# A change to a kernel

A Trainium2 kernel in raw Bass. Each change is traced through the code before it is run; then its result is given, and at the end why.

## The inputs

From the reference program:

~~~python
D_MODEL = 1024
BATCH = 1
SEQ = 256
DEPTH = 1
RET_WIDTH = D_MODEL
RET_HEADS = 8
RET_HEAD_DIM = RET_WIDTH // RET_HEADS
RET_CHUNK = 128
ROPE_BASE = 10000.0
LRU_WIDTH = D_MODEL
LRU_BLOCKS = 8
LRU_BLOCK_DIM = LRU_WIDTH // LRU_BLOCKS
LRU_C = 8.0
CONV_WIDTH = 4
MIX_WIDTH = RET_WIDTH + LRU_WIDTH
IN_SPLITS = (RET_WIDTH, 2 * RET_WIDTH, 3 * RET_WIDTH, 4 * RET_WIDTH, 4 * RET_WIDTH + LRU_WIDTH)
IN_WIDTH = 4 * RET_WIDTH + 2 * LRU_WIDTH
NORM_EPS = 1e-6
D_MIX = D_MODEL
HEAD_DIM = 64
ATTN_WIDTH = D_MIX // 2
CONV_WIDTH_2 = D_MIX // 4
POOL_WIDTH = D_MIX - ATTN_WIDTH - CONV_WIDTH_2
N_ATTN_HEADS = ATTN_WIDTH // HEAD_DIM
POOL_WINDOWS = (2, 4, 8, 16)
N_POOL_GROUPS = len(POOL_WINDOWS)
POOL_GROUP = POOL_WIDTH // N_POOL_GROUPS
CONV_K = 3
MOBA_BLOCK = 256
MOBA_TOP_K = 3
NUM_BUCKETS = 32
MAX_DISTANCE = 1024
D_FF = ((8 * D_MODEL // 3 + 255) // 256) * 256
IN_COLS = 3 * ATTN_WIDTH + 3 * CONV_WIDTH_2 + POOL_WIDTH
DEEPNORM_ALPHA = (2.0 * DEPTH) ** 0.25
def setup_inputs(seed=0):
    out = dict(first_inputs(seed))
    for name, value in second_inputs(seed + 1).items():
        if name != "x":
            out[name + "_2"] = value
    for name, value in third_inputs(seed + 2).items():
        if name != "x":
            out[name + "_3"] = value
    return out
def setup_inputs(seed=0):
    import zlib
    import numpy as np
    out = dict(_drawn_inputs(seed))
    spreads = {}
    factors = {'conv_b': 3.721,
     'gate_a_b': 8.0,
     'gate_x_b': 8.0,
     'mem_norm_3': 8.0,
     'ffn1_norm_3': 5.315,
     'xattn_norm_3': 8.0,
     'ffn2_norm_3': 5.523,
     'rwkv_w1_3': 8.0,
     'rwkv_w2_3': 8.0,
     'rwkv_a0_3': 6.872,
     'rwkv_k_k_3': 8.0,
     'rwkv_k_a_3': 5.341,
     'rwkv_ln_w_3': 6.423,
     'rwkv_ln_b_3': 8.0,
     'gmlp_v_norm_3': 33.467,
     'gmlp_b_s_3': 5.336}
    for name, (base, spread) in spreads.items():
        noise = np.random.default_rng([zlib.crc32(name.encode()), seed]).standard_normal(out[name].shape)
        drawn = base * np.exp(spread * noise) if base else spread * noise
        out[name] = __import__('jax').numpy.asarray(drawn.astype(out[name].dtype))
    for name, factor in factors.items():
        out[name] = (out[name] * factor).astype(out[name].dtype)
    return out
~~~

## The kernel

This version passes the check below. Parts that the changes do not touch are left out, as marked.

~~~python
import math
from contextlib import ExitStack
import numpy as np
import concourse.bass as bass
from concourse import mybir
F32 = mybir.dt.float32
ALU = mybir.AluOpType
ACT = mybir.ActivationFunctionType
AX = mybir.AxisListType
P = 128
T = 256
C = 1024
KB = C // P
# ... lines 14 to 19 left out
def plan():
# ... lines 21 to 30 left out
    unit, bank, out = 0, 0, {}
    for name, np_, nd in stages:
        out[name] = (unit, bank)
        unit, bank = unit + np_ + nd, bank + np_
# ... lines 35 to 51 left out
def constants():
# ... lines 53 to 58 left out
    half = (i[:, None] // 64 == i[None, :] // 64)
# ... lines 60 to 62 left out
    inv = (f(10000.0) ** (-np.arange(0, P, 2, dtype=f) / f(P))).astype(f)
# ... lines 64 to 97 left out
LEVELS = (1, 2, 4, 8, 16, 32)
# ... lines 99 to 128 left out
class Ctx:
    def __init__(self, nc, ctx, io):
        self.nc, self.io = nc, io
        self.S = Sems(nc, ctx)
# ... lines 133 to 157 left out
        self.ps = ctx.enter_context(nc.psum_tensor("ps", [P, 8, 512], F32))
    def p(self, name, j=0, n=1):
        return self.par[:, PCOL[name] + j:PCOL[name] + j + n]
    def c(self, name):
        a, b = CCOL[name]
        return self.con[:, a:b]
# ... lines 164 to 172 left out
    def bank(self, q):
# ... lines 174 to 231 left out
def d_unit(c, pe, n, x2, first, last, j=None, before_fourth=None):
# ... lines 233 to 280 left out
    mm = c.nc.tensor.matmul
# ... lines 282 to 289 left out
        ins = mm(c.ps[:, 4, T + n * P:T + n * P + P], c.small[:, 234 + n:235 + n].to_broadcast([P, P]), c.c("ident"),
                 start=True, stop=True)
# ... lines 292 to 295 left out
        mm = c.nc.tensor.matmul(c.ps[:, 4, 0:T], c.c("mean_c"), c.sq[:, b, :], start=b == 0, stop=b == 1)
# ... lines 297 to 407 left out
def prepare_weights(c, pool, name, part=slice(None)):
    S, v = c.S, c.nc.gpsimd
    i = FAST_ORDER.index(name)
    end = FAST_Z[FAST_ORDER[i + 1]] if i + 1 < len(FAST_ORDER) else len(FAST_UNIT)
    for z in range(FAST_Z[name], end)[part]:
# ... lines 413 to 419 left out
        v.tensor_tensor(s[:, 1], s[:, 0], a[0][0], ALU.subtract).then_inc(S["fw_ready"], 1)
        v.tensor_tensor(a[1][0], a[0][0], a[1][0], ALU.subtract).then_inc(S["fw_ready"], 1)
        pool.wait_ge(S["fw_ready"], 4 * z + 2)
        v.tensor_tensor(s[:, 2], a[0][1], s[:, 1], ALU.subtract).then_inc(S["fw_ready"], 1)
# ... lines 424 to 431 left out
def fast_products(c, pe, n, z, pairs, xs, ts, g, first, last, before_t=None, token_major=False,
                  before_last=None, between=None):
    mm = c.nc.tensor.matmul
# ... lines 435 to 460 left out
def fast_tensor(c, pe, name, f):
    S = c.S
# ... lines 463 to 486 left out
    for u in range(FFI):
        n, z = n0 + 2 * FFI + u, FAST_Z[name] + 2 * FFI - plain + u
        pe.wait_ge(S["fw_ready"], 4 * z + 4)
        at = 4 * u
        while at < 4 * u + 4:
# ... lines 492 to 502 left out
            at = pairs[-1] + 1
        ins.then_inc(S[f"unit_done{n % UNITS}"], 1)
def copy_first(c, act, g):
    act.wait_ge(c.S["fast_bank0"], g + 1)
    c.nc.scalar.activation(first_product(c, g), fast_bank(c, g, 0)[:, 0:P], ACT.Copy).then_inc(c.S["fast_p1"], 1)
def fast_scalar(c, act, name, f):
    S, nc = c.S, c.nc
    _, q0 = PLAN[name]
    g = FAST_G[name]
    def first(g):
# ... lines 513 to 535 left out
def fast_sum(c, dve, g, out, complete, ch):
    v, S = c.nc.vector, c.S
    two = c.ps[:, fast_base(g):fast_base(g) + 2, :].rearrange("p b n -> p (b n)")
# ... lines 539 to 546 left out
    ch.step(v.tensor_tensor(out[:, 3 * P:4 * P], two[:, 4 * P:5 * P], out[:, 2 * P:3 * P], ALU.add))
    mid = out[:, P:3 * P].rearrange("p (a t) -> p a t", a=2)
    v.tensor_tensor(mid, two.rearrange("p (a t) -> p a t", a=8)[:, 3:7:3, :], mid, ALU.add)\
        .then_inc(S["fast_read"], 1)
def spread_input(c, dve, x, xt, sem, count):
# ... lines 552 to 555 left out
    v.tensor_tensor(xt[:, 0], b[0][1], b[0][0], ALU.subtract).then_inc(sem, 1)
    v.tensor_tensor(xt[:, 1], b[1][1], b[0][1], ALU.subtract).then_inc(sem, 1)
    dve.wait_ge(sem, count + 1)
    v.tensor_tensor(xt[:, 2], b[1][1], xt[:, 0], ALU.subtract).then_inc(sem, 1)
    dve.wait_ge(sem, count + 3)
    v.tensor_tensor(xt[:, 3], b[1][0], xt[:, 2], ALU.subtract).then_inc(sem, 1)
def fast_vector(c, dve, name, f, ch):
    S, v = c.S, c.nc.vector
# ... lines 564 to 567 left out
    for i in range(FFI):
# ... lines 569 to 587 left out
        v.tensor_tensor(yt4[:, 0:2, :], y4[:, 1:4:2, :], y4[:, 0:2, :], ALU.subtract).then_inc(S["spread"], 1)
        dve.wait_ge(S["spread"], k + 2)
        v.tensor_tensor(yt4[:, 2, :], y4[:, 3, :], yt4[:, 0, :], ALU.subtract).then_inc(S["spread"], 1)
        dve.wait_ge(S["spread"], k + 3)
        v.tensor_tensor(yt4[:, 3, :], y4[:, 2, :], yt4[:, 2, :], ALU.subtract).then_inc(S["spread"], 1)
def fast_residual(c, dve, name, f, scale, gain, ch):
    S, r = c.S, RESID.index(name)
# ... lines 595 to 631 left out
def b1_scalar(c, act):
    S, nc, W = c.S, c.nc, c.work
# ... lines 634 to 637 left out
    for u in range(2, 4):
        c.wait_done(act, n0 + u)
        c.read(nc.scalar.activation(c.pad[:, 2 * u:2 * u + 2, 3:3 + T],
                                    c.bank(q0 + u).rearrange("p (m t) -> p m t", m=2), ACT.Copy), q0 + u)
    def lru_gates(n):
# ... lines 643 to 646 left out
        bank = c.ps[:, 6 + n % 2, :]
        nc.scalar.activation(tmp[:, 0, :], bank[:, 0:T], ACT.Tanh, scale=0.5,
                             bias=c.small[:, 64 + n:65 + n]).then_inc(S["b1_gate_r"], 1)
        nc.scalar.activation(tmp[:, 1, :], bank[:, T:2 * T], ACT.Tanh, scale=0.5,
# ... lines 651 to 656 left out
    for u in range(8):
        if u < 2:
            c.wait_done(act, n0 + u)
            head = c.bank(q0 + 2 + u)
# ... lines 661 to 666 left out
        nc.scalar.activation(c.hid[0:64, u % 2, :], head[64:128, :], ACT.Copy, scale=-1.0)\
            .then_inc(S["b1_half_turn"], 1)
        nc.scalar.activation(c.hid[64:128, u % 2, :], head[0:64, :], ACT.Copy)\
# ... lines 670 to 673 left out
    for u in range(4):
        copy_first(c, act, 6 + u)
        act.wait_ge(S["fast_read"], 6 + u + 1)
        nc.scalar.activation(v[:, :, u * 256:u * 256 + 256].rearrange("p t (i n) -> p i t n", i=2),
                             c.t1[:, u % 2, :].rearrange("p (i t n) -> p i t n", i=2, t=2), ACT.Copy)\
# ... lines 679 to 685 left out
    def gate(u):
# ... lines 687 to 689 left out
        nc.scalar.activation(c.th[:, u % 2, :], c.bank(qg + u), ACT.Tanh, scale=0.5)\
# ... lines 691 to 693 left out
    for p in range(5):
# ... lines 695 to 702 left out
        if p < 4:
            act.wait_ge(S["b1_o"], p + 1)
            nc.scalar.activation(c.t1[:, 0, :], c.ps[:, 6, :], ACT.Copy).then_inc(S["b1_o_read"], 1)
# ... lines 706 to 710 left out
    S, nc, W = c.S, c.nc, c.work
# ... lines 712 to 810 left out
def b1_vector(c, dve, ch):
    S, nc, W = c.S, c.nc, c.work
# ... lines 813 to 862 left out
    def rotate(u):
        q0 = PLAN["b1_q"][1] + 2
        dst = W[u // 4][:, 2 * (u % 4):2 * (u % 4) + 2, :].rearrange("p a b -> p (a b)")
        dve.wait_ge(S["b1_half_turn"], 2 * u + 2)
        c.read(v.tensor_tensor(dst, c.bank(q0 + u), c.c("cos"), ALU.mult), q0 + u)
        ch.step(v.tensor_tensor(c.t1[:, u % 2, :], c.hid[:, u % 2, :], c.c("sin"), ALU.mult))
        c.wait_read(dve, q0 + u)
        v.tensor_tensor(dst, dst, c.t1[:, u % 2, :], ALU.add).then_inc(S["b1_rotated"], 1)
# ... lines 871 to 873 left out
    def turned(u):
# ... lines 875 to 904 left out
    for u in range(2, 8):
# ... lines 906 to 908 left out
        turned(u)
# ... lines 910 to 920 left out
    def gate(u):
        dst = W[3 + u // 4][:, 2 * (u % 4):2 * (u % 4) + 2, :].rearrange("p a b -> p (a b)")
        dve.wait_ge(S["b1_gate_tanh"], u + 1)
        c.read(v.scalar_tensor_tensor(out=dst, in0=c.th[:, u % 2, :], scalar=1.0, in1=c.bank(qg + u),
                                      op0=ALU.add, op1=ALU.mult), qg + u)
    def retention_out(p):
        sl = (slice(None), slice(2 * p, 2 * p + 2), slice(None))
        dve.wait_ge(S["b1_var_read"], p + 1)
        ch.step(v.reciprocal(W[9][sl], W[9][sl]))
        dve.wait_ge(S["b1_cen_sq"], p + 1)
        c.wait_read(dve, qg + p)
        ch.step(v.scalar_tensor_tensor(out=W[0][sl], in0=W[0][sl], scalar=0.5, in1=W[9][sl],
                                       op0=ALU.mult, op1=ALU.mult))
        v.tensor_tensor(W[0][sl], W[0][sl], W[3][sl], ALU.mult).then_inc(S["b1_y"], 1)
# ... lines 935 to 942 left out
    def lru_out(p):
        sl = (slice(None), slice(2 * p, 2 * p + 2), slice(None))
        c.wait_read(dve, qg + 4 + p)
        v.scalar_tensor_tensor(out=W[7][sl], in0=W[5][sl], scalar=0.5, in1=W[4][sl],
                               op0=ALU.mult, op1=ALU.mult).then_inc(S["b1_y_lru"], 1)
    for p in range(5):
# ... lines 949 to 962 left out
        if p < 4:
            dve.wait_ge(S["b1_mean"], p + 1)
            v.tensor_tensor(W[0][:, 2 * p:2 * p + 2, :].rearrange("p a b -> p (a b)"), c.t1[:, 0, :],
                            c.ps[:, 7, :], ALU.subtract).then_inc(S["b1_cen"], 1)
# ... lines 967 to 976 left out
def at(v, step, j):
    return v if j is None else j * step + v
def ln_tensor(c, pe, k):
    S, mm = c.S, c.nc.tensor.matmul
# ... lines 981 to 1001 left out
def ln_scalar(c, act, k):
    S = c.S
# ... lines 1004 to 1011 left out
    def kept(u):
# ... lines 1013 to 1015 left out
        A(token_view(c.work[9])[:, :, u * 256:u * 256 + 256].rearrange("p t (i n) -> p i t n", i=2),
          c.hid[:, u % 2, :].rearrange("p (i t n) -> p i t n", i=2, t=2), ACT.Copy).then_inc(S["mem_v_kept"], 1)
# ... lines 1018 to 1032 left out
def ln_vector(c, dve, k, n, gain, ch):
    S, v = c.S, c.nc.vector
# ... lines 1035 to 1053 left out
    for b in range(KB):
        v.tensor_tensor(c.h[:, b, :], c.h[:, b, :], c.ps[:, 4, 0:T], ALU.subtract)\
# ... lines 1056 to 1068 left out
    def scaled(b):
        v.scalar_tensor_tensor(out=c.h[:, b, :], in0=c.h[:, b, :], scalar=c.p(gain, b), in1=ln_rstd(c),
                               op0=ALU.mult, op1=ALU.mult).then_inc(S["ln_scaled"], 1)
    def gained(b):
        dve.wait_ge(S["ln_out"], 8 + 2 * b + 2)
        gain_blocks(c, b, gain_of("ffn1_norm_3", 0), c.h)
        add_squares(c, dve, NK["l0_ffn1"], b)
# ... lines 1076 to 1087 stand in the diff
        summed(3)
    else:
        dve.wait_ge(S["late_loaded"], 32)
        gained(0)
        gained(1)
        summed(2)
# ... lines 1094 to 1097 left out
    W = c.work
# ... lines 1099 to 1102 left out
        cb, cc, cx, pin = (W[2][:, i:i + 2, :] for i in (0, 2, 4, 6))
# ... lines 1104 to 1112 left out
def b2_tensor(c, pe):
    S, nc, V, mm = c.S, c.nc, b2_views(c), c.nc.tensor.matmul
# ... lines 1115 to 1125 left out
    for s in range(11):
# ... lines 1127 to 1146 left out
        if 2 <= s < 10:
# ... lines 1148 to 1152 left out
            for k in range(3):
                ins = nc.tensor.transpose(c.ps[:, 6, k * P:k * P + P], pr[:, k * P:k * P + P], c.c("ident"))
# ... lines 1155 to 1183 left out
    name, S = "mem_k" if u < 4 else "mem_v", c.S
# ... lines 1185 to 1198 left out
def b2_scalar(c, act):
    S, nc, V = c.S, c.nc, b2_views(c)
# ... lines 1201 to 1204 left out
    for u in range(2, 6):
# ... lines 1206 to 1208 left out
        if u < 4:
            dst = (V.q if u < 2 else V.k)[:, 2 * (u % 2):2 * (u % 2) + 2, :]
            src = c.bank(q0 + u).rearrange("p (m t) -> p m t", m=2)
        else:
            dst = V.v[:, :, (u - 4) * 256:(u - 4) * 256 + 256]
            src = c.bank(q0 + u).rearrange("p (m n) -> p m n", m=2)
        c.read(nc.scalar.activation(dst, src, ACT.Copy), q0 + u)
    for s in range(11):
# ... lines 1217 to 1223 left out
        if s in B2_UNITS:
            n, q = PLAN[B2_UNITS[s]]
            dst = {1: V.pin, 3: V.cc, 5: V.cx, 8: V.cb}[s]
            c.wait_done(act, n)
            c.read(nc.scalar.activation(dst, c.bank(q).rearrange("p (m t) -> p m t", m=2), ACT.Copy), q)
        if 2 <= s < 10:
# ... lines 1230 to 1233 left out
            nc.scalar.activation(V.pt[hd % 2], c.ps[:, 6, 0:384], ACT.Copy).then_inc(S["b2_pt"], 1)
        if s >= 4 and s % 2 == 0:
            b = s // 2 - 2
            act.wait_ge(S["b2_o"], 2 * b + 2)
            nc.scalar.activation(V.mix[:, b, :], c.ps[:, 7, 256 * (b % 2):256 * (b % 2) + 256], ACT.Copy)\
# ... lines 1239 to 1242 left out
def b2_vector(c, dve, ch):
    S, nc, V = c.S, c.nc, b2_views(c)
# ... lines 1245 to 1262 left out
    def pool_mixer():
        inv = c.c("pool_inv").rearrange("p (m t) -> p m t", m=2)
        for i in range(4):
            e = 64 * (i % 2)
            ch.step(v.tensor_tensor(V.pooled[e:e + 64, i // 2, :], V.sums[i][e:e + 64, i // 2, :],
                                    inv[e:e + 64, i // 2, :], ALU.mult))
        v.tensor_tensor(V.pooled, V.pooled, V.pin, ALU.subtract).then_inc(S["b2_mixed"], 1)
# ... lines 1270 to 1317 left out
        ins = v.tensor_scalar(V.mix[:, 6 + b, :], c.ps[:, 5, b * T:b * T + T], c.p("pool_scale_2", b), None,
                              ALU.mult)
# ... lines 1320 to 1333 left out
def conv_scalar(c, act, V):
    S, nc = c.S, c.nc
    n0, q0 = PLAN["b2_ffn"]
    def tap0(i, g):
        src = (c.t1, c.hid)[g][:, i % 2, :]
        act.wait_ge(S["fast_read"], FAST_G["b2_ffn"] + 2 * i + 1 + g)
        nc.scalar.activation(conv_bank(c, g), src, ACT.Copy).then_inc(S["b2_tap0"], 1)
# ... lines 1341 to 1344 left out
    def keep(i):
        act.wait_ge(S["spread"], spread_count(0, i) + 1)
        nc.scalar.activation(conv_bank(c, 3), ffn_view(c, i)[0], ACT.Copy).then_inc(S["b2_kept"], 1)
# ... lines 1348 to 1360 left out
def conv_vector(c, dve, V, ch):
    S, v = c.S, c.nc.vector
    n0, q0 = PLAN["b2_ffn"]
    half, kept = conv_bank(c, 2), conv_bank(c, 3)
# ... lines 1365 to 1374 left out
    def hidden(i):
        dve.wait_ge(S["b2_tap"], 8 * i + 8)
        dve.wait_ge(S["b2_half"], i + 1)
        v.scalar_tensor_tensor(out=ffn_view(c, i)[0], in0=half, scalar=0.5,
                               in1=V.cv[2 + i % 2].rearrange("p m t -> p (m t)"),
                               op0=ALU.mult, op1=ALU.mult).then_inc(S["spread"], 1)
    def spread_hidden(i):
# ... lines 1382 to 1385 left out
        v.tensor_tensor(yt4[:, 0:2, :], k4[:, 1:4:2, :], y4[:, 0:2, :], ALU.subtract).then_inc(S["spread"], 1)
        dve.wait_ge(S["spread"], k + 2)
        v.tensor_tensor(yt4[:, 2, :], k4[:, 3, :], yt4[:, 0, :], ALU.subtract).then_inc(S["spread"], 1)
        dve.wait_ge(S["spread"], k + 3)
        v.tensor_tensor(yt4[:, 3, :], k4[:, 2, :], yt4[:, 2, :], ALU.subtract).then_inc(S["spread"], 1)
    for i in range(FFI):
# ... lines 1392 to 1400 left out
        v.scalar_tensor_tensor(out=half, in0=half, scalar=1.0, in1=V.cv[i % 2].rearrange("p m t -> p (m t)"),
# ... lines 1402 to 1421 left out
X_OUT, X_TURNED = (4, 7, 6, 7), (5, 6, 5, 5)
def x_spread(c, hd):
    return c.work[5][:, 2 * hd:2 * hd + 2, :].rearrange("p j t -> p (j t)")
def xattn_tensor(c, pe, i):
    S, nc, W, mm = c.S, c.nc, c.work, c.nc.tensor.matmul
# ... lines 1427 to 1442 left out
    for s in range(7):
        if s < 4:
# ... lines 1445 to 1449 left out
            for n in range(2):
                for k in range(2):
                    ins = mm(c.bank(q0 + s)[:, n * T:n * T + T], W[0][:, 2 * s + k, n * P:n * P + P],
# ... lines 1453 to 1456 left out
        if 2 <= s < 6:
            hd = s - 2
            pe.wait_ge(S["x_prob"], 4 * i + hd + 1)
            if hd >= 2:
                pe.wait_ge(S["x_pt"], 4 * i + hd)
            for k in range(2):
                for n in range(2):
                    col = (2 * k + n) * P
                    ins = nc.tensor.transpose(c.ps[:, X_TURNED[hd], col:col + P],
                                              W[2][:, 2 * hd + n, k * P:k * P + P], c.c("ident"))
            ins.then_inc(S["x_turned"], 1)
        if s >= 3:
            hd = s - 3
            pe.wait_ge(S["x_pt"], 4 * i + hd + 1)
# ... lines 1471 to 1479 left out
            ins.then_inc(S["x_o"], 1)
# ... lines 1481 to 1493 left out
def xattn_scalar(c, act, i, r):
    S, nc, W = c.S, c.nc, c.work
    if r is None:
        rms_root(c, act, NK[f"l{i}_x"])
    else:
        rms_scalar(c, act, NK[f"l{i}_x"], r)
# ... lines 1500 to 1506 stand in the diff
                nc.scalar.activation(W[2][:, 2 * s + n, :], c.bank(q0 + s)[:, n * T:n * T + T], ACT.Exp,
                                     scale=1.0 / 16, bias=c.small[:, 4 * s + n:4 * s + n + 1],
                                     accum_out=c.small[:, 32 + 4 * s + n:33 + 4 * s + n])\
# ... lines 1510 to 1523 stand in the diff
            nc.scalar.activation(W[1][:, 2 * hd:2 * hd + 2, :],
                                 c.ps[:, X_OUT[hd], :].rearrange("p (d q) -> p d q", d=2), ACT.Copy)\
                .then_inc(S["x_o_read"], 1)
    name = f"l{i}_xo"
    for b in range(4):
        copy_first(c, act, g0 + 2 + b)
        act.wait_ge(S["h_ready"], 4 * RESID.index(name) + b + 1)
        squares(c, NK[AFTER[name]], b, c.h)
def xattn_vector(c, dve, i, ch, gain):
    S, W, v, m = c.S, c.work, c.nc.vector, c.small
# ... lines 1534 to 1544 left out
    def spread(hd):
# ... lines 1546 to 1549 left out
        v.tensor_tensor(yt4[:, 0:2, :], o4[:, 1:4:2, :], y4[:, 0:2, :], ALU.subtract).then_inc(S["spread"], 1)
        dve.wait_ge(S["spread"], k + 1)
        v.tensor_tensor(yt4[:, 2, :], o4[:, 3, :], yt4[:, 0, :], ALU.subtract).then_inc(S["spread"], 1)
        dve.wait_ge(S["spread"], k + 2)
        v.tensor_tensor(yt4[:, 3, :], o4[:, 2, :], yt4[:, 2, :], ALU.subtract).then_inc(S["spread"], 1)
    def largest(hd):
        dve.wait_ge(S["x_scores"], 4 * i + hd + 1)
        ch.step(v.tensor_reduce(m[:, 64:66], c.bank(q0 + hd).rearrange("p (n k) -> p n k", n=2), AX.X, ALU.max))
# ... lines 1558 to 1575 left out
    for hd in range(4):
# ... lines 1577 to 1585 left out
    S, W, mm = c.S, c.work, c.nc.tensor.matmul
# ... lines 1587 to 1638 left out
def gmlp_scalar(c, act):
    S, nc, W = c.S, c.nc, c.work
# ... lines 1641 to 1643 left out
    act.dma_start(W[3][:, :, :].rearrange("p a b -> p (a b)"),
                  c.spatial_b.rearrange("(a n) -> a n", a=1).to_broadcast([P, 2048])).then_inc(S["gm_loaded"], 16)
    n1, q1 = PLAN["gm_u"]
    for u in range(2):
        dst = W[4][:, 2 * u:2 * u + 2, :]
        c.wait_read(act, q1 + u)
        nc.scalar.activation(dst, dst, ACT.Gelu_apprx_tanh).then_inc(S["gm_u_first"], 1)
    for u in range(8):
        copy_first(c, act, g0 + u)
        act.wait_ge(S["fast_read"], g0 + u + 1)
        halves = c.t1[:, u % 2, :].rearrange("p (i t f) -> p t i f", i=2, t=2)
        dst = [W[n][:, :, :].rearrange("p a b -> p (a b)")[:, u * 256:u * 256 + 256] for n in range(2)]
        for n in range(2):
            nc.scalar.activation(dst[n].rearrange("p (i f) -> p i f", i=2), halves[:, n],
                                 ACT.Gelu_apprx_tanh).then_inc(S["gm_v0"], 1)
        act.wait_ge(S["gm_v0"], 2 * u + 2)
        for n in range(2):
            nc.scalar.activation((c.sq, W[6])[n][:, u, :], dst[n], ACT.Square,
# ... lines 1662 to 1668 left out
    def keep(p):
        act.wait_ge(S["gm_y"], p + 1)
        nc.scalar.activation(c.ps[:, p % 4, :], gm_pair(c, p), ACT.Copy).then_inc(S["gm_kept"], 1)
# ... lines 1672 to 1689 left out
def gmlp_vector(c, dve, ch, gain):
    S, W, v, m = c.S, c.work, c.nc.vector, c.small
# ... lines 1692 to 1707 left out
    causal = c.c("causal").rearrange("p (a t) -> p a t", a=1).to_broadcast([P, 16, P])
# ... lines 1709 to 1716 left out
    for part in range(4):
        for n in range(2):
            sl = (slice(None), slice(2 * part, 2 * part + 2), slice(None))
            v.tensor_scalar(W[n][sl], W[n][sl], m[:, 6 + n:7 + n], None, ALU.mult).then_inc(S["gm_vn"], 1)
    bs = W[3][:, :, :].rearrange("p a b -> p (a b)").rearrange("p (g t) -> p g t", g=16)
    def gated(p):
        dve.wait_ge(S["gm_sv"], 4 * p + 4)
        for g in (2 * p, 2 * p + 1):
            sv = c.ps[:, p % 4, 256 * (g % 2):256 * (g % 2) + 256].rearrange("p (n t) -> p n t", n=2)
            v.scalar_tensor_tensor(out=sv, in0=sv, scalar=c.p("gmlp_v_norm_3", g),
                                   in1=bs[:, g:g + 1, :].to_broadcast([P, 2, P]),
# ... lines 1728 to 1735 left out
    def spread(p):
# ... lines 1737 to 1740 left out
        v.tensor_tensor(yt4[:, 0:2, :], k4[:, 1:4:2, :], y4[:, 0:2, :], ALU.subtract).then_inc(S["gm_spread"], 1)
        dve.wait_ge(S["gm_spread"], k + 1)
        v.tensor_tensor(yt4[:, 2, :], k4[:, 3, :], yt4[:, 0, :], ALU.subtract).then_inc(S["gm_spread"], 1)
        dve.wait_ge(S["gm_spread"], k + 2)
        v.tensor_tensor(yt4[:, 3, :], k4[:, 2, :], yt4[:, 2, :], ALU.subtract).then_inc(S["gm_spread"], 1)
# ... lines 1746 to 1769 left out
def rw_views(c):
    W = c.work
# ... lines 1772 to 1774 left out
    class V:
# ... lines 1776 to 1782 left out
        vt, kt, bt, at = blocks(tab[:, 1024:3072]), c.xn, W[3], c.sq
        norm = vt
        low, inv = W[2], W[6]
        invt_parts = (blocks(c.hid[:, :, :].rearrange("p a b -> p (a b)")), blocks(tab[:, 0:1024]))
        zed_parts = tuple(blocks(t[:, :, :].rearrange("p a b -> p (a b)")) for t in (c.th, c.t1))
        gk = gv = x1 = W[1]
        rk, rb, a1, mt, rt = W[0], W[4], c.sq, W[2], W[7]
# ... lines 1790 to 1793 left out
def rw_invt(V, b):
    return V.invt_parts[b // 4][:, b % 4, :]
def rw_zed(V, b):
    return V.zed_parts[b // 4][:, b % 4, :]
def half(e):
    return slice(64 * e, 64 * e + 64)
def slot(n, e):
    return slice(128 * n + 64 * e, 128 * n + 64 * e + 64)
def in_bank(b, n, e):
    return slice(256 * (b % 2) + 128 * n + 64 * e, 256 * (b % 2) + 128 * n + 64 * e + 64)
def chunk(ch):
    return slice(64 * ch, 64 * ch + 64)
def problems(g):
    return [(b, n, e, cc) for b in (2 * g, 2 * g + 1) for n in range(2) for e in range(2) for cc in range(2)]
def rw_flat(x):
    return x.rearrange("p b (s t) -> p (b s) t", t=64)
def rw_split(x):
    return x.rearrange("p b (n r t) -> p r (b n) t", n=2, r=2)
def two_banks(c, first, step, i, width):
    banks = c.ps[:, first:first + step + 1:step, 0:4 * width]
    return banks.rearrange("p r (s x) -> p r s x", x=width)[:, :, :, 64 * i:64 * i + 64]
def solve_step(kind, l, i):
# ... lines 1816 to 1821 stand in the diff
    return slice(128 * (b % 4) + 64 * n, 128 * (b % 4) + 64 * n + 64)
def bonus_bank(p):
    return 0 if p else 6
def vt_bank(g):
    return (3, 4, 5, 0)[g]
def gv_bank(g):
# ... lines 1828 to 1830 left out
def solved_bank(c, bank):
    return c.ps[:, bank, :].rearrange("p (s i t) -> p s i t", i=2, t=64)
def both_solved(c, b):
    return c.big[:, 1:NWORK + 1:NWORK - 1, b, :].rearrange("p i (s t) -> p s i t", t=64)
def rw_tensor(c, pe):
    S, nc, W, V, mm = c.S, c.nc, c.work, rw_views(c), c.nc.tensor.matmul
    tr = nc.tensor.transpose
    ident = c.c("ident")
# ... lines 1839 to 1853 left out
        ins = mm(c.ps[:, 5, 0:T], V.lora1[:, k, 128:256], W[6][:, k, :], start=k == 0, stop=k == KB - 1)
# ... lines 1855 to 1896 left out
    def bonus_sum(p):
        pe.wait_ge(S["rw_rk"], 2 * p + 2)
        if p:
            pe.wait_ge(S["rw_copied"], 4 + 4 * p)
# ... lines 1901 to 1908 left out
    for g in range(4):
        for b in (2 * g, 2 * g + 1):
            for n in range(2):
                ins = mm(c.ps[:, vt_bank(g), in_bank(b, n, 0).start:in_bank(b, n, 1).stop],
                         W[2][:, b, n * P:n * P + P], c.c("centre_h"), start=True, stop=True)
        ins.then_inc(S["rw_vt_mm"], 1)
    for p in range(4):
        two = (2 * p, 2 * p + 1)
        every = problems(p)
# ... lines 1918 to 1920 left out
        for b, n, e, cc in every:
            ch = 2 * n + cc
            ins = mm(c.ps[half(cc), 1 + e, 128 * (b % 2) + 64 * n:128 * (b % 2) + 64 * n + 64],
                     W[0][half(e), b, chunk(ch)], W[4][half(e), b, chunk(ch)], start=True, stop=True)
        ins.then_inc(S["rw_pair"], 1)
        pe.wait_ge(S["rw_tilde"], 4 * p + 3)
        if p == 0:
            pe.wait_ge(S["rw_copied"], 2)
        else:
            pe.wait_ge(S["rw_masked"], p)
            pe.wait_ge(S["rw_mats"], 3 * p - 2)
        for b, n, e, cc in every:
            ch = 2 * n + cc
            out = c.ps[half(cc), 3 + e, 256 * (b % 2) + 128 * n:256 * (b % 2) + 128 * n + 128]
            ins = mm(out.rearrange("p (a t) -> p a t", a=2), W[4][half(e), b, chunk(ch)],
                     c.big[half(e), 0:8:7, b, chunk(ch)], start=True, stop=True)
        ins.then_inc(S["rw_pair"], 1)
        if p == 0:
            pe.wait_ge(S["rw_copied"], 3)
        for b in two:
            for n in range(2):
                ins = tr(c.ps[:, 5, in_bank(b, n, 0).start:in_bank(b, n, 1).stop], W[4][:, b, n * P:n * P + P], ident)
        ins.then_inc(S["rw_pair"], 1)
        pe.wait_ge(S["rw_bonus"], p + 1)
        if p == 0:
            pe.wait_ge(S["rw_copied"], 4)
        for b in two:
            for n in range(2):
# ... lines 1949 to 1959 stand in the diff
            ch = 2 * n + cc
# ... lines 1961 to 1966 stand in the diff
            pe.wait_ge(S["rw_mats"], 10)
        elif g == 1:
            pe.wait_ge(S["rw_copied"], 4 + 16)
        elif g == 3:
            pe.wait_ge(S["rw_mats"], 11)
        for b, n, e, cc in problems(g):
            ins = mm(c.ps[half(cc), gv_bank(g), in_bank(b, n, e)], V.gk[half(cc), b, slot(n, e)], V.vt[half(cc), b, slot(n, e)],
# ... lines 1974 to 2008 stand in the diff
                     c.big[half(cc), 1:NWORK + 1:NWORK - 1, b, slot(n, e)], start=True, stop=True)
        ins.then_inc(S["rw_post_mm"], 1)
    for g in range(4):
        pe.wait_ge(S["rw_copied"], 44 + g + 1)
        pe.wait_ge(S["rw_post"], 0 + g + 1)
        for b, n, e, cc in problems(g):
            ch = 2 * n + cc
            out = c.ps[half(e), post_bank(g) + cc, 256 * (b % 2) + 128 * n:256 * (b % 2) + 128 * n + 128]
            ins = mm(out.rearrange("p (a t) -> p a t", a=2), V.a1[half(cc), b, slot(n, e)],
                     c.big[half(cc), 3:5, b, slot(n, e)], start=True, stop=True)
        ins.then_inc(S["rw_post_mm"], 1)
    def y_products(j, left, right, first=False):
        for b in range(4 * j, 4 * j + 4):
            for n in range(2):
                for e in range(2):
                    for cc in range(2):
                        at = 128 * (b % 4) + 64 * n
                        ins = mm(c.ps[half(e), 4 + 2 * j + cc, at:at + 64], left[half(cc), b, slot(n, e)],
                                 right[half(cc), b, slot(n, e)], start=first and b % 4 == 0 and n == 0,
                                 stop=False, skip_group_check=True)
        return ins
    def s_products(ch, left, right, first=False):
        n, cc = ch // 2, ch % 2
        for b in range(KB):
            for e in range(2):
                ins = mm(c.ps[half(e), ch, 64 * b:64 * b + 64], left[half(cc), b, slot(n, e)],
                         right[half(cc), b, slot(n, e)], start=first and b == 0,
                         stop=ch == 0 and not first, skip_group_check=True)
        return ins
    def s_base(ch):
        s_products(ch, V.kt, V.vt, True)
        s_products(ch, V.bt, V.x1).then_inc(S["rw_q" if ch == 0 else "rw_s_base"], 1)
    def s_carry(ch):
        pe.wait_ge(S["rw_s_base"], ch)
        pe.wait_ge(S["rw_state"], ch)
        for b in range(KB):
            for e in range(2):
                ins = mm(c.ps[half(e), ch, 64 * b:64 * b + 64], V.mt[half(e), b, chunk(ch)],
                         V.state[ch - 1][half(e), b, :], start=False, stop=True, skip_group_check=True)
        ins.then_inc(S["rw_q"], 1)
    def y_state(ch, j):
        n, cc = ch // 2, ch % 2
        for b in range(4 * j, 4 * j + 4):
            for e in range(2):
                at = 128 * (b % 4) + 64 * n
                ins = mm(c.ps[half(e), 4 + 2 * j + cc, at:at + 64], V.state[ch - 1][half(e), b, :],
                         V.rt[half(e), b, chunk(ch)], start=False, stop=True, skip_group_check=True)
        return ins
    pe.wait_ge(S["rw_copied"], 48 + 2)
    pe.wait_ge(S["rw_post"], 4 + 2)
    y_products(0, V.vt, V.rk, True)
    pe.wait_ge(S["rw_copied"], 48 + 3)
    pe.wait_ge(S["rw_post"], 4 + 3)
    s_base(0)
    y_products(1, V.vt, V.rk, True)
    s_base(1)
    pe.wait_ge(S["rw_copied"], 48 + 4)
# ... lines 2066 to 2091 left out
def rw_scalar(c, act):
    S, nc, W, V = c.S, c.nc, c.work, rw_views(c)
    A = nc.scalar.activation
    lone_root(c, act, NK["l0_mix"])
    def projected(name, u, dst):
        n0, q0 = PLAN[name]
        c.wait_done(act, n0 + u)
        c.read(A(dst[:, 2 * u:2 * u + 2, :], c.bank(q0 + u).rearrange("p (m t) -> p m t", m=2), ACT.Copy), q0 + u)
# ... lines 2100 to 2110 left out
    def low_rank(b):
# ... lines 2112 to 2115 left out
        A(W[5][:, b, :], c.ps[:, b0, T:2 * T], ACT.Copy).then_inc(S["rw_z_read"], 1)
# ... lines 2117 to 2120 left out
    A(c.sq[:, 4, :], c.ps[:, 6, 0:T], ACT.Copy).then_inc(S["rw_lora_g"], 1)
    A(c.sq[0:64, 0, :], c.ps[0:64, 4, 0:T], ACT.Tanh).then_inc(S["rw_lora_act"], 1)
    A(c.sq[64:128, 0, :], c.ps[64:128, 4, 0:T], ACT.Copy).then_inc(S["rw_lora_act"], 1)
# ... lines 2124 to 2148 left out
        if p >= 2:
            act.wait_ge(S["rw_tilde"], 4 * (p - 1))
        A(V.grow[p % 2], c.xn[:, pair, :], ACT.Exp, scale=DECAY_SCALE).then_inc(S["rw_exp"], 1)
        A(c.xn[:, pair, :], c.xn[:, pair, :], ACT.Exp, scale=-DECAY_SCALE).then_inc(S["rw_exp"], 1)
    def evict(p):
        pair = slice(2 * p, 2 * p + 2)
# ... lines 2155 to 2161 stand in the diff
    exps(0)
    exps(1)
    projected("rw_v", 1, W[2])
    projected("rw_v", 2, W[2])
    exps(2)
    exps(3)
    projected("rw_v", 3, W[2])
    for g in range(4):
        act.wait_ge(S["rw_vt_mm"], g + 1)
        act.wait_ge(S["rw_keyed"], g + 1)
        A(V.vt[:, 2 * g:2 * g + 2, :], c.ps[:, vt_bank(g), :].rearrange("p (b x) -> p b x", b=2), ACT.Copy)\
            .then_inc(S["rw_copied"], 1)
    for p in range(4):
        evict(p)
    for g in range(4):
        act.wait_ge(S["rw_post_mm"], 0 + g + 1)
        A(V.gv[:, 2 * g:2 * g + 2, :], c.ps[:, gv_bank(g), :].rearrange("p (b x) -> p b x", b=2), ACT.Copy)\
            .then_inc(S["rw_copied"], 1)
    for l in range(1, 6):
# ... lines 2181 to 2187 stand in the diff
    for g in range(4):
        act.wait_ge(S["rw_post"], 4 + g + 1)
        A(rw_split(V.mt[:, 2 * g:2 * g + 2, :]), two_banks(c, post_bank(g), 1, 0, 128), ACT.Copy)\
            .then_inc(S["rw_copied"], 1)
    try_root(c, act, 3)
    for i, (j, cc) in enumerate(((0, 0), (1, 0), (0, 1), (1, 1))):
        act.wait_ge(S["rw_y"], i + 1)
        A(rw_split(W[6][:, 4 * j:4 * j + 4, :])[:, cc], c.ps[:, 4 + 2 * j + cc, :].rearrange("p (s t) -> p s t", t=64),
# ... lines 2196 to 2202 left out
def rw_vector(c, dve, ch, gain):
    S, W, V, v = c.S, c.work, rw_views(c), c.nc.vector
# ... lines 2205 to 2211 left out
    for b in range(KB):
        v.tensor_tensor(c.pad[:, b, 1:T + 1], c.xg[:, b, :], rstd, ALU.mult).then_inc(S["xn_ready"], 1)
        dve.wait_ge(S["xn_ready"], 8 * NK["l0_mix"] + b + 1)
        ch.step(v.tensor_tensor(W[0][:, b, :], c.pad[:, b, 0:T], c.pad[:, b, 1:T + 1], ALU.subtract))
# ... lines 2216 to 2224 left out
    def unit_keys(g):
        sl = (slice(None), slice(2 * g, 2 * g + 2), slice(None))
        dve.wait_ge(S["rw_norm"], g + 1)
        dve.wait_ge(S["rw_kk_sq"], g + 1)
        ch.step(v.tensor_scalar(V.norm[sl], V.norm[sl], 1e-12, None, ALU.max))
        ch.step(v.reciprocal(V.norm[sl], V.norm[sl]))
        v.tensor_tensor(W[0][sl], W[0][sl], V.norm[sl], ALU.mult).then_inc(S["rw_keyed"], 1)
# ... lines 2232 to 2249 left out
    def keyed(p):
        sl = (slice(None), slice(2 * p, 2 * p + 2), slice(None))
        dve.wait_ge(S["rw_keyed"], p + 1)
        dve.wait_ge(S["rw_ka"], 2 * p + 2)
        ch.step(v.tensor_tensor(W[4][sl], W[4][sl], W[0][sl], ALU.mult))
    def tilde(p):
        sl = (slice(None), slice(2 * p, 2 * p + 2), slice(None))
        dve.wait_ge(S["rw_exp"], 2 * p + 1)
        dve.wait_ge(S["rw_rk"], 2 * p + 2)
        v.tensor_tensor(W[4][sl], W[4][sl], V.grow[p % 2], ALU.mult).then_inc(S["rw_tilde"], 1)
        dve.wait_ge(S["rw_exp"], 2 * p + 2)
        a, shrink = (x[sl].rearrange("p b (n t) -> p b n t", t=CHUNK) for x in (W[0], c.xn))
        v.tensor_tensor(a[:, :, :, 1:CHUNK], a[:, :, :, 1:CHUNK], shrink[:, :, :, 0:CHUNK - 1], ALU.mult)\
            .then_inc(S["rw_tilde"], 1)
        v.tensor_tensor(W[7][sl], W[7][sl], c.xn[sl], ALU.mult).then_inc(S["rw_tilde"], 1)
        ch.step(v.tensor_copy(V.pend[:, 2 * p:2 * p + 2, :], c.xn[:, 2 * p:2 * p + 2, CHUNK - 1:T:CHUNK]))
        v.tensor_tensor(W[1][sl], W[1][sl], V.grow[p % 2], ALU.mult).then_inc(S["rw_tilde"], 1)
    def masked(name):
        return c.c(name).rearrange("p (a s t) -> p a s t", a=1, s=1).to_broadcast([P, 2, 4, 64])
    def bonus(p):
        sl = (slice(None), slice(2 * p, 2 * p + 2), slice(None))
# ... lines 2271 to 2274 left out
        v.tensor_tensor(V.bonus[sl], c.ps[:, bonus_bank(p), :].rearrange("p (m t) -> p m t", m=2), W[2][sl], ALU.mult)\
            .then_inc(S["rw_bonus"], 1)
    def mats(p):
        sl = (slice(None), slice(2 * p, 2 * p + 2), slice(None))
        dve.wait_ge(S["rw_pair"], 6 * p + 2)
        v.tensor_tensor(rw_split(V.inv[sl]), two_banks(c, 3, 1, 0, 128), masked("level1"), ALU.mult)\
            .then_inc(S["rw_masked"], 1)
# ... lines 2282 to 2288 stand in the diff
            .then_inc(S["rw_mats"], 1)
    for u in range(3):
        scaled_keys(u)
        key_free(2 * u)
        key_free(2 * u + 1)
    unit_keys(0)
    scaled_keys(3)
    unit_keys(1)
    key_free(6)
# ... lines 2298 to 2304 left out
    unit_keys(3)
    keyed(3)
    tilde(2)
    bonus(0)
    tilde(3)
    for p in range(4):
# ... lines 2311 to 2333 stand in the diff
                                               scalar=c.p("rwkv_ln_b_3", b), in1=W[5][:, b, :],
                                               op0=ALU.add, op1=ALU.mult))
                ch.step(v.tensor_scalar(W[5][:, b, :], W[5][:, b, :], c.p("rwkv_ln_w_3", b), None, ALU.mult))
    for g in range(4):
        dve.wait_ge(S["rw_post_mm"], 4 + g + 1)
        v.tensor_scalar(both_solved(c, 2 * g + 1), solved_bank(c, post_bank(g) + 1), -1.0, None, ALU.mult)\
            .then_inc(S["rw_post"], 1)
    for g in range(4):
        dve.wait_ge(S["rw_post_mm"], 8 + g + 1)
        x = rw_split(V.rt[:, 2 * g:2 * g + 2, :])
        v.tensor_tensor(x, x, two_banks(c, post_bank(g), 1, 1, 128), ALU.add).then_inc(S["rw_post"], 1)
    for i in range(3):
        end = V.pend[:, :, i:i + 1].to_broadcast([P, 8, 64])
# ... lines 2347 to 2354 left out
    for i, (j, cc) in enumerate(((0, 0), (1, 0), (0, 1), (1, 1))):
        dve.wait_ge(S["rw_y_sq"], i + 1)
        gate = rw_split(W[5][:, 4 * j:4 * j + 4, :])[:, cc]
# ... lines 2358 to 2360 left out
    for g in range(4):
        dve.wait_ge(S["rw_gn_std"], g + 1)
        for part in ((slice(2 * g, 2 * g + 1), slice(2 * g + 1, 2 * g + 2)) if g < 2 else (slice(2 * g, 2 * g + 2),)):
            sl = (slice(None), part, slice(None))
            ch.step(v.reciprocal(W[2][sl], W[2][sl]))
            ch.step(v.tensor_tensor(W[5][sl], W[5][sl], W[2][sl], ALU.mult))
            v.tensor_tensor(W[7][sl], W[5][sl], V.bonus[sl], ALU.add).then_inc(S["rw_out"], 1)
# ... lines 2368 to 2393 left out
def b3_vector(c, dve, ch):
# ... lines 2395 to 2404 left out
    rstd = rstd.rearrange("p (a t) -> p a t", a=1).to_broadcast([P, 2, T])
# ... lines 2406 to 2411 left out
def build(nc, x, params, consts, late_consts, stream, decay, gates, rel_bias, w_pool, bias_rows, mem, lora1,
          lora_wa, lora_g, spatial, spatial_b, out):
    with ExitStack() as ctx:
        c = Ctx(nc, ctx, None)
        S = c.S
# ... lines 2417 to 2465 left out
        def _(pool):
# ... lines 2467 to 2471 left out
            pool.dma_start(bias_rows.rearrange("h p y -> h p y"),
                           c.relg[0:8, :].rearrange("h (a y) -> h a y", a=1).to_broadcast([8, P, 384]))\
# ... lines 2474 to 2497 left out
            eye = c.c("eye").rearrange("p (a t) -> p a t", a=1).to_broadcast([P, 8, 64])
            for p in range(4):
                inv = rw_flat(V.inv[:, 2 * p:2 * p + 2, :])
                pool.wait_ge(S["rw_masked"], p + 1)
                nc.gpsimd.tensor_tensor(inv, eye, inv, ALU.subtract).then_inc(S["rw_eye"], 1)
# ... lines 2503 to 2585 left out
~~~

## The check

Each version is built for the chip and then run in the instruction-level simulator with its race detector on. The run must end, and the outputs must be finite and agree with the reference within bounds. A version can fail by a data race, a semaphore race, a deadlock, NaN or inf, wrong values, a read of memory that it has not written, or a refusal by the build. The simulator fills memory that was never written with NaN and refuses most reads of bytes that still belong to an earlier tile.

## Change 1, to the kernel above

~~~diff
--- before.py
+++ after.py
@@ -1076,12 +1076,10 @@
     summed(0)
     dve.wait_ge(S["ln_std"], k + 1)
     ch.step(v.reciprocal(ln_rstd(c), c.std[:, 0:T]))
-    for b in range(4 if k == 0 else KB):
+    for b in range(KB):
         scaled(b)
     summed(1)
     if k == 0:
-        for b in range(4, 8):
-            scaled(b)
         dve.wait_ge(S["ln_out"], 8)
         spread_input(c, dve, c.h, c.work[6], S["spread"], spread_count(0))
         summed(2)
@@ -1500,7 +1498,16 @@
     _, q0 = PLAN[f"l{i}_xq"]
     g0 = FAST_G[f"l{i}_x"]
     copy_first(c, act, g0)
+    def probabilities_kept(hd):
+        act.wait_ge(S["x_turned"], 4 * i + hd + 1)
+        if hd >= 2:
+            act.wait_ge(S["x_o"], 4 * i + hd - 1)
+        nc.scalar.activation(W[4][:, 2 * (hd % 2):2 * (hd % 2) + 2, :],
+                             c.ps[:, X_TURNED[hd], :].rearrange("p (k q) -> p k q", k=2), ACT.Copy)\
+            .then_inc(S["x_pt"], 1)
     for s in range(7):
+        if s == 3:
+            probabilities_kept(1)
         if s < 4:
             act.wait_ge(S["x_max"], 4 * i + s + 1)
             for n in range(2):
@@ -1510,14 +1517,8 @@
                     .then_inc(S["x_exp"], 1)
         if s == 1:
             copy_first(c, act, g0 + 1)
-        if 2 <= s < 6:
-            hd = s - 2
-            act.wait_ge(S["x_turned"], 4 * i + hd + 1)
-            if hd >= 2:
-                act.wait_ge(S["x_o"], 4 * i + hd - 1)
-            nc.scalar.activation(W[4][:, 2 * (hd % 2):2 * (hd % 2) + 2, :],
-                                 c.ps[:, X_TURNED[hd], :].rearrange("p (k q) -> p k q", k=2), ACT.Copy)\
-                .then_inc(S["x_pt"], 1)
+        if s in (2, 4, 5):
+            probabilities_kept(s - 2)
         if s >= 3:
             hd = s - 3
             act.wait_ge(S["x_o"], 4 * i + hd + 1)
@@ -1816,6 +1817,8 @@
     return 8 * (l - 1) + {"t": (1, 2, 4, 5), "z": (3, 6), "q": (7, 8)}[kind][i]
 def mask_step(kind, l, g):
     return 8 * (l - 1) + {"z": 0, "q": 4}[kind] + g + 1
+def solve_banks(l):
+    return (0, 4) if l % 2 else (4, 0)
 def halves(j):
     return [(b, n, e, cc) for b in range(4 * j, 4 * j + 4) for n in range(2) for e in range(2) for cc in range(2)]
 def at_slot(b, n):
@@ -1949,11 +1952,6 @@
                 ins = tr(c.ps[:, 0, in_bank(b, n, 0).start:in_bank(b, n, 1).stop], W[0][:, b, n * P:n * P + P], ident)
         ins.then_inc(S["rw_pair"], 1)
         pe.wait_ge(S["rw_tilde"], 4 * p + 4)
-        pe.wait_ge(S["rw_copied"], 4 + 4 * p + 2)
-        for b in two:
-            for n in range(2):
-                ins = tr(c.ps[:, 5, in_bank(b, n, 0).start:in_bank(b, n, 1).stop], W[1][:, b, n * P:n * P + P], ident)
-        ins.then_inc(S["rw_pair"], 1)
         if p:
             pe.wait_ge(S["rw_mats"], 3 * p)
         for b, n, e, cc in every:
@@ -1961,6 +1959,11 @@
             out = c.ps[half(cc), 6 + e, 256 * (b % 2) + 128 * n:256 * (b % 2) + 128 * n + 128]
             ins = mm(out.rearrange("p (a t) -> p a t", a=2), W[1][half(e), b, chunk(ch)],
                      c.big[half(e), 0:8:7, b, chunk(ch)], start=True, stop=True)
+        ins.then_inc(S["rw_pair"], 1)
+        pe.wait_ge(S["rw_copied"], 4 + 4 * p + 2)
+        for b in two:
+            for n in range(2):
+                ins = tr(c.ps[:, 5, in_bank(b, n, 0).start:in_bank(b, n, 1).stop], W[1][:, b, n * P:n * P + P], ident)
         ins.then_inc(S["rw_pair"], 1)
     for g in range(4):
         if g == 0:
@@ -1974,35 +1977,37 @@
                      start=True, stop=True)
         ins.then_inc(S["rw_post_mm"], 1)
     for l in range(1, 6):
+        turned, z_base = solve_banks(l)
         for j in range(2):
             if l == 1:
                 pe.wait_ge(S["rw_eye"], 2 * j + 2)
                 if j == 1:
                     pe.wait_ge(S["rw_copied"], 24)
                     pe.wait_ge(S["rw_mats"], 12)
-            else:
-                pe.wait_ge(S["rw_inv"], mask_step("q", l - 1, 2 * j + 1))
             for g in (2 * j, 2 * j + 1):
+                if l > 1:
+                    pe.wait_ge(S["rw_inv"], mask_step("q", l - 1, g))
                 for b in (2 * g, 2 * g + 1):
                     for n in range(2):
-                        ins = tr(c.ps[:, g, in_bank(b, n, 0).start:in_bank(b, n, 1).stop],
+                        ins = tr(c.ps[:, turned + g, in_bank(b, n, 0).start:in_bank(b, n, 1).stop],
                                  V.inv[:, b, n * P:n * P + P], ident)
                 ins.then_inc(S["rw_solve_mm"], 1)
             if l == 1 and j == 0:
                 pe.wait_ge(S["rw_copied"], 20 + 2)
             for b, n, e, cc in halves(j):
-                ins = mm(c.ps[half(e), 4 + 2 * j + cc, at_slot(b, n)], V.low[half(cc), b, slot(n, e)],
+                ins = mm(c.ps[half(e), z_base + 2 * j + cc, at_slot(b, n)], V.low[half(cc), b, slot(n, e)],
                          V.inv[half(cc), b, slot(n, e)], start=True, stop=True)
             ins.then_inc(S["rw_solve_mm"], 1)
         for j in range(2):
-            pe.wait_ge(S["rw_inv"], mask_step("z", l, 2 * j + 1))
             pe.wait_ge(S["rw_copied"], 24 + 4 * (l - 1) + 2 * j + 2)
-            for b, n, e, cc in halves(j):
-                ins = mm(c.ps[half(cc), 2 * j + e, at_slot(b, n)], rw_invt(V, b)[half(e), slot(n, cc)],
-                         rw_zed(V, b)[half(e), slot(n, cc)], start=True, stop=True)
+            for g in (2 * j, 2 * j + 1):
+                pe.wait_ge(S["rw_inv"], mask_step("z", l, g))
+                for b, n, e, cc in problems(g):
+                    ins = mm(c.ps[half(cc), turned + 2 * j + e, at_slot(b, n)], rw_invt(V, b)[half(e), slot(n, cc)],
+                             rw_zed(V, b)[half(e), slot(n, cc)], start=True, stop=True)
             ins.then_inc(S["rw_solve_mm"], 1)
     for g in range(4):
-        pe.wait_ge(S["rw_inv"], mask_step("q", 5, 2 * (g // 2) + 1))
+        pe.wait_ge(S["rw_inv"], mask_step("q", 5, g))
         for b, n, e, cc in problems(g):
             out = c.ps[half(cc), post_bank(g) + b % 2, 256 * n + 128 * e:256 * n + 128 * e + 128]
             ins = mm(out.rearrange("p (a t) -> p a t", a=2), V.inv[half(cc), b, slot(n, e)],
@@ -2155,7 +2160,7 @@
         act.wait_ge(S["rw_bonus"], p + 1)
         act.wait_ge(S["rw_pair"], 6 * p + 1)
         A(rw_split(V.low[:, pair, :]), two_banks(c, 1, 1, 0, 64), ACT.Copy).then_inc(S["rw_copied"], 1)
-        for dst, bank, v in ((V.bt, 5, 3), (V.at, 0, 4), (V.kt, 5, 5)):
+        for dst, bank, v in ((V.bt, 5, 3), (V.at, 0, 4), (V.kt, 5, 6)):
             act.wait_ge(S["rw_pair"], 6 * p + v)
             A(dst[:, pair, :], c.ps[:, bank, :].rearrange("p (b x) -> p b x", b=2), ACT.Copy)\
                 .then_inc(S["rw_copied"], 1)
@@ -2181,7 +2186,8 @@
         for g in range(4):
             act.wait_ge(S["rw_solve_mm"], solve_step("t", l, g))
             A(V.invt_parts[g // 2][:, 2 * (g % 2):2 * (g % 2) + 2, :],
-              c.ps[:, g, :].rearrange("p (b x) -> p b x", b=2), ACT.Copy).then_inc(S["rw_copied"], 1)
+              c.ps[:, solve_banks(l)[0] + g, :].rearrange("p (b x) -> p b x", b=2), ACT.Copy)\
+                .then_inc(S["rw_copied"], 1)
     for g in range(4):
         act.wait_ge(S["rw_post_mm"], 4 + g + 1)
         A(both_solved(c, 2 * g), solved_bank(c, post_bank(g)), ACT.Copy, scale=-1.0).then_inc(S["rw_copied"], 1)
@@ -2282,7 +2288,7 @@
         dve.wait_ge(S["rw_pair"], 6 * p + 3)
         v.tensor_tensor(rw_split(V.rb[sl]), two_banks(c, 3, 1, 1, 128), masked("upto"), ALU.mult)\
             .then_inc(S["rw_mats"], 1)
-        dve.wait_ge(S["rw_pair"], 6 * p + 6)
+        dve.wait_ge(S["rw_pair"], 6 * p + 5)
         v.tensor_tensor(rw_split(V.gk[sl]), two_banks(c, 6, 1, 0, 128), masked("before"), ALU.mult)\
             .then_inc(S["rw_mats"], 1)
         v.tensor_tensor(rw_split(V.rk[sl]), two_banks(c, 6, 1, 1, 128), masked("upto"), ALU.mult)\
@@ -2311,23 +2317,22 @@
         mats(p)
         if p < 3:
             bonus(p + 1)
-    def four_blocks(i):
-        return c.ps[:, i, :].rearrange("p (b n t) -> p b n t", b=4, n=2)
-    def strip(x, i):
-        return x.rearrange("p b (n r t) -> p r b n t", n=2, r=2)[:, i]
-    def level(l):
-        return c.c(f"level{LEVELS[l]}").rearrange("p (a b t) -> p a b t", a=1, b=1).to_broadcast([P, 4, 2, 64])
+    def two_blocks(first, g):
+        return c.ps[:, first + 2 * (g // 2):first + 2 * (g // 2) + 2, 256 * (g % 2):256 * (g % 2) + 256]\
+            .rearrange("p r (s t) -> p r s t", t=64)
     for l in range(1, 6):
+        turned, z_base = solve_banks(l)
+        level = masked(f"level{LEVELS[l]}")
         for j in range(2):
             dve.wait_ge(S["rw_solve_mm"], solve_step("z", l, j))
-            for cc in range(2):
-                v.tensor_tensor(strip(V.zed_parts[j], cc), four_blocks(4 + 2 * j + cc), level(l), ALU.mult)\
-                    .then_inc(S["rw_inv"], 1)
+            for g in (2 * j, 2 * j + 1):
+                x = rw_split(V.zed_parts[j][:, 2 * (g % 2):2 * (g % 2) + 2, :])
+                v.tensor_tensor(x, two_blocks(z_base, g), level, ALU.mult).then_inc(S["rw_inv"], 1)
         for j in range(2):
             dve.wait_ge(S["rw_solve_mm"], solve_step("q", l, j))
-            for e in range(2):
-                x = strip(V.inv[:, 4 * j:4 * j + 4, :], e)
-                v.tensor_tensor(x, x, four_blocks(2 * j + e), ALU.subtract).then_inc(S["rw_inv"], 1)
+            for g in (2 * j, 2 * j + 1):
+                x = rw_split(V.inv[:, 2 * g:2 * g + 2, :])
+                v.tensor_tensor(x, x, two_blocks(turned, g), ALU.subtract).then_inc(S["rw_inv"], 1)
         if l < 5:
             for b in (2 * l - 2, 2 * l - 1):
                 ch.step(v.scalar_tensor_tensor(out=V.bonus[:, b, :], in0=V.bonus[:, b, :],
~~~

### Trace

1. The hunks in order.
   - `ln_vector`: `scaled(4..7)` moves ahead of `summed(1)` for k=0 (`c.h`, `ln_scaled`).
   - `xattn_scalar`: the copy of turned probabilities for head 1 goes ahead of the exp of s=3 (bank 6, W[4], `x_pt`, `x_exp`).
   - `solve_banks(l)`: (0,4) for odd l, (4,0) for even l.
   - `rw_tensor`, pairs: the banks 6/7 product becomes `rw_pair` 6p+5 and the W[1] transpose into bank 5 becomes 6p+6.
   - `rw_tensor`, solve: alternating banks, waits on `rw_inv` per g, final wait `mask_step("q", 5, g)`.
   - `rw_scalar`: `kt` waits for 6p+6, and the turned copies read `solve_banks(l)[0] + g`.
   - `rw_vector`: `gk` waits for 6p+5, and the masks and subtractions go per g through `two_blocks`.

2. `ln_vector`. Can moving `scaled` deadlock or read early? `scaled(b)` has no wait of its own. It needs `ln_rstd`, finished by `ch.step(v.reciprocal(...))`, and the centred `c.h`. Both come before b=0 and serve all eight blocks. The increments of `ln_scaled` keep their order. Closed.

3. `xattn_scalar`. New ACT order: exp0, exp1, exp2, kept(0), kept(1), exp3, output 0, kept(2), and so on. kept(1) waits for `x_turned` 4i+2. On PE that is the transpose of s=3, which needs `x_prob` 4i+2, after the scores of head 3. Heads 0 and 1 have their exps already. The DVE loop and the score waits are left out, so whether probability 1 waits for exp3 is not visible; nothing printed makes it. `x_pt` still counts heads 0,1,2,3. Transposes 2 and 3 wait for `x_pt` 4i+2 and 4i+3, which free bank 5. No printed fault.

4. Solve steps. PE increments per level: t0, t1, z0, t2, t3, z1, q0, q1, that is 1..8, matching `solve_step`. DVE increments `rw_inv` for z g=0..3, then q g=0..3: l=1 gives 1..4 and 5..8, l=5 gives 33..36 and 37..40. `mask_step` agrees.

5. Solve layout. For g=1, `two_blocks(4, 1)` is banks 4,5, columns 256..511. `at_slot(2,0)` is 256 and `at_slot(3,1)` is 448, so blocks 2 and 3 lie there. The bank dimension is cc for z and e for q, the same r that `rw_split` takes from `slot(n, r)`. The shapes are [P,2,4,64] on every operand, with `masked` giving that shape. Closed.

6. Solve banks. At l=1, t and q use 0..3 and z uses 4..7. At l=2, t(0) enters bank 4 after `rw_inv` 5; the z reads ended at 4. t(1) waits for 6. Then z(2, j=0) enters banks 0,1, whose q(1) results were read by steps 5 and 6. j=1 does the same with banks 6,7 and 2,3 after 7 and 8. At l=3 the roles swap back with the same counts, and l=5 ends with q in 0..3. q(l,j) overwrites turned banks after `rw_copied` 24+4(l-1)+2j+2, for example 26 at l=1, which covers ACT's copies. DVE reading z for g=1 while PE writes q for g=0 touches different banks. Closed.

7. First products after the solve: g=0 now waits for 37 while DVE may still read banks 0,1 for g=1. `post_bank` is left out. The later waits (y into 4,5 after two groups, s into 0 after the third) fit g=0 away from 0,1, but do not prove it. This stays open and is not charged.

8. Pair counts at p=0: low 1, banks 3/4 2, bt 3, at 4, the 6/7 product 5, the kt transpose 6. ACT's tuple (3,4,6) agrees. At p=3 the counts are 19..24, and kt waits for 24. Bank 5 is rewritten only after `rw_copied` 4+4p+2, which includes bt's copy. Closed.

9. Does the 6/7 product lose protection now that it precedes the `rw_copied` wait? At p=0, `bonus_bank(0)` is 6. PE has waited for `rw_bonus` 1 before the bank 0 transposes, so DVE's read of bank 6 is done. For p≥1, `rw_mats` 3p means gk and rk of p-1 were read. W[1] is ready by `rw_tilde` 4p+4. Closed.

10. Does the earlier `gk` wait release something that another instruction still reads? DVE now does `dve.wait_ge(S["rw_pair"], 6 * p + 5)` and then writes `V.gk[sl]`. The views say `gk = gv = x1 = W[1]`, so this writes W[1], blocks 2p and 2p+1, all 128 partitions.

11. Readers of those bytes on PE: the 6/7 product (`W[1][half(e), b, chunk(ch)]`), which ends in increment 5, and then
    `tr(c.ps[:, 5, ...], W[1][:, b, n * P:n * P + P], ident)` for b in `two`, ending in increment 6. Count 5 covers only the first. Before the change this transpose carried 5 and the product 6, so DVE's wait for 6 covered both.

12. Could another chain put the transpose first? Trip p=0: PE finishes count 5, then stands at `pe.wait_ge(S["rw_copied"], 6)` for ACT's low and bt copies. DVE has done `masked` at 2 and `rb` at 3, passes at 5, and writes W[1] blocks 0,1. DVE waits here on no `rw_copied` value and on no pair count 6. PE's wait is for ACT, not for DVE. In the other direction, the transpose does not wait for `rw_mats` 2. Neither order is imposed. p=1 (count 11 against 12) and p=3 (23 against 24) are the same.

13. `rk = W[0]` for comparison: its readers are the transpose at count 4 and earlier products, and the product at 5 reads W[0] and W[7] through `c.big[..., 0:8:7, ...]`. Count 5 covers them. Only W[1] is exposed. The Trainium skill's overview says that engines run in parallel, synchronize only through semaphores, and that unsynchronized access to the same memory is a hazard.

14. Weighing. The solve's counts and banks hold, with one hidden bank function open. The W[1] overwrite by DVE against the PE transpose that feeds `V.kt` is unordered on every trip, p=0 to 3, and is met before the solve. Where DVE wins, `kt` would hold masked scores as well, but the race detector would be expected to report the unordered pair first. The forecast is a data race on W[1].

Verdict before the run: it fails with a data race (chance of passing: 4 in 100).

### Result

The version failed with a data race.

~~~text
RaceCondition: Single-core race (core 0)
WRITE(sb_work) without proper synchronization with prior op READ(sb_work) which is PE instruction #3395, but this WRITE is only synchronized with PE instructions through #3392.
Prior Instruction I-5366 :  PE Matmult out=[dt.float32@ps_set+2816:[[4096, 128], [1, 128]]] in=[dt.float32@sb_con_set:[[2688, 128], [1, 128]], dt.float32@sb_work_set+2304:[[22528, 128], [1, 128]]] start_tensor_calc=True stop_tensor_calc=True is_transpose=True tile_size=(128, 128) tile_position=(0, 0) 
Current Instruction I-13402 : DVE TensorTensor wait:S[rw_pair]>=5 out=[dt.float32@sb_work_set+2048:[[22528, 128], [64, 2], [128, 4], [1, 64]]] in=[dt.float32@ps_set+3072:[[4096, 128], [128, 8], [1, 64]], dt.float32@sb_con_set+640:[[2688, 128], [0, 2], [0, 4], [1, 64]]] op=AluOpType.mult  update:S[rw_mats]++1
~~~

## Trying a fix

Steps 10 to 12 found it. DVE's `gk` write to `sb_work`, released by `S[rw_pair]>=5` at p=0, races PE #3395, the W[1] transpose counted 6; DVE knows PE only through #3392. The wait must return to 6p+6, the transpose's new count; the reordered PE work stays.

~~~diff
--- before.py
+++ after.py
@@ -2289,5 +2289,5 @@
         v.tensor_tensor(rw_split(V.rb[sl]), two_banks(c, 3, 1, 1, 128), masked("upto"), ALU.mult)\
             .then_inc(S["rw_mats"], 1)
-        dve.wait_ge(S["rw_pair"], 6 * p + 5)
+        dve.wait_ge(S["rw_pair"], 6 * p + 6)
         v.tensor_tensor(rw_split(V.gk[sl]), two_banks(c, 6, 1, 0, 128), masked("before"), ALU.mult)\
             .then_inc(S["rw_mats"], 1)
~~~

Count 6p+6 follows both the 6/7 product and the W[1] transpose, so both readers precede the write on all four trips. PE reaches it after `rw_copied` 6+4p, which needs ACT's low and bt copies; neither waits for `mats(p)`, so no cycle appears. The remaining risk is hidden: `post_bank` against the early wait for 37, and the left-out attention loop. The later bank waits suggest that group 0 avoids banks 0 and 1. Chance of passing: 86 in 100.

The patched version passed the check.

The pass confirms that count 6p+6 covers both PE readers of W[1] before `gk` is written. The patch cures the fault; it was not run on a chip. It gives up the earlier start of the masks: `rk`, which needs only count 5, now stands behind `gk`'s wait for 6. Writing `rk` first would keep that overlap, but the last `gk` would then be `rw_mats` 12, so the `g == 3` wait for 11 would have to become 12. The solve and attention hunks were not tested alone.

## Why change 1 failed

The deciding rule comes from the skill overview: engines run in parallel, and only semaphores order their accesses to the same memory. A wait covers only the PE reads that end at or below its count. Before the change, DVE's wait for 6 lay above the transpose's 5 and so covered it.

A chip would be exposed too: PE may be held for ACT's `rw_copied` while DVE overwrites W[1], and `kt` would then receive masked scores (not run).

The trace in hindsight. The forecast was right, and steps 10 to 12 decided it. The message confirms the p=0 trip; the same overlap at p=1 to 3 follows from the code but is not reported. Step 13's separation also holds in the code: `rk` needs no more than count 5, though in the patched version it follows `gk`'s wait for 6.

Step 3 rested on left-out DVE and score waits, and step 7 on the unprinted `post_bank`. The patched version has both the attention reorder and the earlier per-group waits. Its pass settles those doubts for the simulator, not for a chip.

To carry over. When two instruction groups that count on one semaphore are swapped, go through every wait on that semaphore, changed or not. List the earlier accesses, aliases included, that conflict with what follows the wait, and check that each is covered by an increment at or below the wait's value or is ordered by another chain. When the waiting writes are reordered in turn, recount the waits on their own semaphore.
